# A change to a kernel

A Trainium2 kernel in raw Bass. Each change is traced through the code before it is run; then its result is given, and at the end why.

## The inputs

From the reference program:

~~~python
D_MODEL = 1024
BATCH = 1
SEQ = 1024
DEPTH = 2
GRID_W = 64
CTX_LEN = 256
N_MIXERS = 3
BLOCK = 128
ROPE_THETA = 10000.0
LN_EPS = 1e-5
RMS_EPS = 1e-6
DN_ALPHA = (2.0 * DEPTH) ** 0.25
DN_BETA = (8.0 * DEPTH) ** -0.25
A_HEADS = 16
A_KV_HEADS = 4
A_GROUP = A_HEADS // A_KV_HEADS
A_HEAD_DIM = D_MODEL // A_HEADS
A_WINDOW = 128
A_Q_COLS = A_HEADS * A_HEAD_DIM
A_KV_COLS = A_KV_HEADS * A_HEAD_DIM
A_IN_COLS = A_Q_COLS + 2 * A_KV_COLS
B_HEADS = 16
B_NOPE = 64
B_ROPE = 32
B_V = 64
B_Q_RANK = 512
B_KV_RANK = 256
B_IN_COLS = B_Q_RANK + B_KV_RANK + B_ROPE
C_HEADS = 8
C_HEAD_DIM = D_MODEL // (2 * C_HEADS)
C_V_DIM = 2 * C_HEAD_DIM
C_IN_COLS = 3 * C_HEADS * 2 * C_HEAD_DIM
N_GROUPS = 4
EXPERTS_PER_GROUP = 8
N_EXPERTS = N_GROUPS * EXPERTS_PER_GROUP
TOP_K = 2
D_EXPERT = 512
MOE_BLOCK = 128
N_A = len(range(0, DEPTH, N_MIXERS))
N_B = len(range(1, DEPTH, N_MIXERS))
N_C = len(range(2, DEPTH, N_MIXERS))
kernel_name = "hybrid_interleaved_diffusion_block"
~~~

The reference program's inputs, by name, type and shape:

~~~text
x: float32 [1, 1024, 1024]
c: float32 [1, 1024]
ctx: float32 [1, 256, 1024]
c_ctx: float32 [1024]
ada_w: float32 [2, 1024, 6144]
ada_b: float32 [2, 6144]
ln_mix_g: float32 [2, 1024]
ln_mix_b: float32 [2, 1024]
ln_ffn_g: float32 [2, 1024]
ln_ffn_b: float32 [2, 1024]
win_w_in: float32 [1, 1024, 1536]
win_w_out: float32 [1, 1024, 1024]
win_sink: float32 [1, 16]
mla_w_in: float32 [1, 1024, 800]
mla_q_norm: float32 [1, 512]
mla_kv_norm: float32 [1, 256]
mla_w_uq: float32 [1, 512, 1536]
mla_w_ukv: float32 [1, 256, 2048]
mla_w_out: float32 [1, 1024, 1024]
dif_w_in: float32 [0, 1024, 3072]
dif_lambda: float32 [0, 4, 64]
dif_subln: float32 [0, 128]
dif_w_out: float32 [0, 1024, 1024]
moe_w_grp: float32 [2, 1024, 4]
moe_b_grp: float32 [2, 4]
moe_w_rt: float32 [2, 1024, 32]
moe_b_rt: float32 [2, 32]
moe_w_gate: float32 [2, 32, 1024, 512]
moe_w_up: float32 [2, 32, 1024, 512]
moe_w_down: float32 [2, 32, 512, 1024]
~~~

## The kernel

This version passes the check below. Parts that the changes do not touch are left out, as marked.

~~~python
from contextlib import ExitStack
import numpy as np
import concourse.bass as bass
from concourse import mybir
from concourse.alu_op_type import AluOpType as ALU
F32 = mybir.dt.float32
BF16 = mybir.dt.bfloat16
I32 = mybir.dt.int32
ACT = mybir.ActivationFunctionType
AX = mybir.AxisListType.X
P = 128
D = 1024
KD = D // P
SEQ, CTX = 1024, 256
TALL = SEQ + CTX
NT_X, NT_C = SEQ // P, CTX // P
NT_ALL = NT_X + NT_C
BANK = 512
# ... lines 19 to 21 left out
A_HEADS, A_KV, A_GROUP, A_HD = 16, 4, 4, 64
A_QK_CHUNKS = (A_HEADS + A_KV) * A_HD // P
A_SCALE = A_HD ** -0.5
B_HEADS, B_NOPE, B_ROPE, B_V = 16, 64, 32, 64
B_QR, B_KVR = 512, 256
B_QD = B_NOPE + B_ROPE
# ... lines 28 to 39 left out
    inv = (np.float32(10000.0) ** (-np.arange(0, axis, 2, dtype=np.float32) / np.float32(axis))).astype(np.float32)
# ... lines 41 to 46 left out
    half = axis // 2
# ... lines 48 to 59 left out
        at = sum(x.shape[1] for x in parts)
# ... lines 61 to 91 left out
def bcast_last(ap, n):
    return ap.unsqueeze(2).broadcast_to([ap.shape[0], ap.shape[1], n])
def bcast_mid(ap, n):
    return ap.unsqueeze(1).broadcast_to([ap.shape[0], n, ap.shape[1]])
class Chain:
    def __init__(self, eng, sem, base=0):
        self.eng, self.sem, self.base, self.n = eng, sem, base, 0
# ... lines 99 to 109 left out
    def settle(self, eng):
        eng.sem_inc(Stage.settled, 1)
# ... lines 112 to 124 left out
    def sb(self, name, shape, dt=F32):
        return self.stack.enter_context(self.nc.sbuf_tensor(f"{self.name}_{name}", shape, dt))
    def ps(self, name, shape):
        return self.stack.enter_context(self.nc.psum_tensor(f"{self.name}_ps_{name}", shape, F32))
    def sem(self, name):
        self.used.append(self.stack.enter_context(self.nc.semaphore(f"{self.name}_{name}")))
        return self.used[-1]
    def pool_dma_sem(self, name):
        return Stage.pool_dma.enter_context(self.nc.semaphore(f"{self.name}_{name}"))
    def sems(self, name, n):
        return [self.sem(f"{name}{i}") for i in range(n)]
def stage_mods(nc, io, dr, const):
    PAIRS = 6 * D // BANK // 2
    BUFS = 4
    with Stage(nc, "mods") as st:
        w = [st.sb(f"w{b}", [P, KD, BANK]) for b in range(BUFS)]
        bias = st.sb("bias", [2, 2, 6 * D])
        rows = st.sb("rows", [2, 2, 6 * D])
        c_col = st.sb("c_col", [P, 2, KD])
        s_col = st.sb("s_col", [P, 2, KD])
        ps = [st.ps(f"ps{b}", [P, BANK]) for b in range(BUFS)]
        w_in, ps_full, ps_free = (st.sems(n, BUFS) for n in ("w_in", "ps_full", "ps_free"))
        c_in, bias_in, s_ready, copied, stored = (st.sem(n) for n in ("c_in", "bias_in", "s_ready", "copied", "stored"))
        with nc.Block() as block:
# ... lines 149 to 152 left out
                def load(i, b):
                    src = io["ada_w"][b // 2].rearrange("(p k) n -> p k n", k=KD)
                    sp.dma_start(w[b][:, :, :], src[:, :, bass.ds((i * 2 + b % 2) * BANK, BANK)]).then_inc(w_in[b], 16)
# ... lines 156 to 176 left out
            def _(dve):
# ... lines 178 to 180 left out
                with dve.Fori(0, PAIRS) as i:
                    for b in range(BUFS):
                        at = bass.ds((i * 2 + b % 2) * BANK, BANK)
# ... lines 184 to 197 left out
def stage_transposed(nc, dr, const, hT, layer):
    with Stage(nc, f"tr{layer}") as st:
        x = [st.sb(f"x{b}", [P, D]) for b in range(2)]
        shift = st.sb("shift", [P, 2, KD])
        scale = st.sb("scale", [P, 2, KD])
        scale1 = st.sb("scale1", [P, 2, KD])
        ps = [st.ps(f"ps{b}", [P, 2 * BANK]) for b in range(2)]
        x_in, ps_full, ps_free_a, ps_free_v = (st.sems(n, 2) for n in ("x_in", "ps_full", "ps_free_a", "ps_free_v"))
        m_in, m_ready = st.sem("m_in"), st.sem("m_ready")
        ident = const("ident")
# ... lines 208 to 213 left out
        with nc.Block() as block:
            @block.sync
            def _(sp):
# ... lines 217 to 219 left out
                def load(i, b):
                    sp.dma_start(x[b][:, :], dr["x"][bass.ds((i * 2 + b) * P, P), :]).then_inc(x_in[b], 16)
# ... lines 222 to 228 left out
            def _(pe):
                def turn(i, b, s):
                    pe.wait_ge(x_in[b], 16 * i + 16)
                    pe.wait_ge(ps_free_a[b], i + 1)
                    pe.wait_ge(ps_free_v[b], i + 1)
                    rows = x[b][:, :].rearrange("t (p k) -> t k p", k=KD)
                    for k in range(KD):
                        last = nc.tensor.transpose(ps[b][:, k * P:(k + 1) * P], rows[:, k, :], ident)
                    last.then_inc(ps_full[b], 1)
# ... lines 238 to 251 left out
            def _(dve):
# ... lines 253 to 255 left out
                nc.vector.tensor_scalar(scale1[:, :, :], scale[:, :, :], 1.0, None, ALU.add).then_inc(m_ready, 1)
                dve.wait_ge(m_ready, 1)
                def out(i, b, s):
                    dve.wait_ge(ps_full[b], i + 1)
                    for k in range(KD // 2, KD):
                        last = nc.vector.tensor_scalar(hT[:, k, bass.ds((i * 2 + b) * P, P)], ps[b][:, k * P:(k + 1) * P],
# ... lines 262 to 264 left out
N_CUTS = [(0, BANK), (BANK, BANK), (2 * BANK, CTX)]
def stage_window_qkv(nc, io, dr, const, hT, v_all):
    with Stage(nc, "qkv") as st:
        w = [st.sb(f"w{b}", [P, KD, P]) for b in range(2)]
        wv = st.sb("wv", [P, KD, A_KV * A_HD])
        raw = [st.sb(f"raw{b}", [P, SEQ]) for b in range(2)]
        rawcos = [st.sb(f"rawcos{b}", [P, SEQ]) for b in range(2)]
        rotsin = [st.sb(f"rotsin{b}", [P, SEQ]) for b in range(2)]
        out = [st.sb(f"out{b}", [P, TALL]) for b in range(2)]
        ps = [st.ps(f"ps{n}", [P, BANK]) for n in range(3)]
        ps_rot = [st.ps(f"rot{n}", [P, BANK]) for n in range(2)]
        w_in, cos_ready, out_ready, stored = (st.sems(n, 2) for n in ("w_in", "cos_ready", "out_ready", "stored"))
# ... lines 277 to 283 stand in the diff
        with nc.Block() as block:
            @block.sync
            def _(sp):
                def load(i, b):
                    sp.dma_start(w[b][:, :, :], w_dram[:, :, bass.ds((i * 2 + b) * P, P)]).then_inc(w_in[b], 16)
                def store(i, b):
                    sp.wait_ge(out_ready[b], i + 2)
                    st.settle(sp)
                    sp.wait_ge(copied[2], 2 * i + b + 2)
                    st.settle(sp)
                    sp.dma_start(dr["qkT"][bass.ds((i * 2 + b) * P, P), :], out[b][:, :]).then_inc(stored[b], 16)
                for b in range(2):
                    sp.sem_inc(stored[b], 16)
                    load(0, b)
                sp.dma_start(wv[:, :, :], w_dram[:, :, A_QK_CHUNKS * P:]).then_inc(wv_in, 16)
                sp.wait_ge(zeros_ready, 1)
                y_rows = dr["y"].rearrange("(b p) d -> p b d", p=P)
                sp.dma_start(y_rows, zeros[:, :].unsqueeze(1).broadcast_to([P, y_rows.shape[1], D])).then_inc(zeroed, 16)
# ... lines 302 to 308 left out
                for b in range(2):
                    sp.wait_ge(stored[b], 16 * PAIRS + 16)
                sp.wait_ge(zeroed, 16)
            @block.tensor
            def _(pe):
# ... lines 314 to 329 left out
                pe.wait_ge(wv_in, 16)
                for t in range(NT_ALL):
                    if t < 3:
                        pe.wait_ge(copied[t], 2 * PAIRS + 1)
                    else:
                        pe.wait_ge(v_read, t - 2)
# ... lines 336 to 338 left out
                    last.then_inc(v_full, 1)
            @block.scalar
            def _(act):
                for n in range(3):
                    act.sem_inc(copied[n], 1)
                with act.Fori(0, PAIRS) as i:
                    for b in range(2):
                        act.wait_ge(cos_ready[b], i + 1)
                        for n in range(2):
                            act.wait_ge(rot_full[n], 2 * i + b + 1)
                            act.wait_ge(ps_full[n], 2 * i + b + 1)
                            nc.scalar.activation(raw[b][:, n * BANK:(n + 1) * BANK], ps[n][:, :], ACT.Copy).then_inc(copied[n], 1)
                        act.wait_ge(ps_full[2], 2 * i + b + 1)
                        act.wait_ge(stored[b], 16 * i + 16)
# ... lines 353 to 362 stand in the diff
                    for b in range(2):
                        for n in range(2):
                            pool.wait_ge(copied[n], 2 * i + b + 2)
                        pool.wait_ge(out_ready[b], i + 1)
                        nc.gpsimd.tensor_tensor(rawcos[b][:, :], raw[b][:, :], cos, ALU.mult).then_inc(cos_ready[b], 1)
            @block.vector
            def _(dve):
# ... lines 370 to 372 left out
                with dve.Fori(0, PAIRS) as i:
                    for b in range(2):
# ... lines 375 to 380 left out
                            dve.wait_ge(rotsin_ready[n], 2 * i + b + 2)
                        dve.wait_ge(cos_ready[b], i + 2)
                        dve.wait_ge(stored[b], 16 * i + 16)
# ... lines 384 to 559 stand in the diff
        w = st.sb("w", [P, KD, B_IN])
        x = [st.sb(f"x{b}", [P, D]) for b in range(2)]
        xT = [st.sb(f"xT{b}", [P, KD, P]) for b in range(2)]
        lat = [st.sb(f"lat{b}", [P, B_IN]) for b in range(2)]
        shift, scale, scale1 = (st.sb(n, [P, 2, KD]) for n in ("shift", "scale", "scale1"))
        q_gain, kv_gain = st.sb("q_gain", [P, B_QR // P]), st.sb("kv_gain", [P, B_KVR // P])
        squares = [st.sb(f"squares{n}", [P, BANK]) for n in range(2)]
        sums, mean, root, rstd = (st.sb(n, [P, 2, 2]) for n in ("sums", "mean", "root", "rstd"))
        kcos, ksin = st.sb("kcos", [P, B_ROPE]), st.sb("ksin", [P, B_ROPE])
        ps_x = [st.ps(f"x{b}", [P, 2 * BANK]) for b in range(2)]
        ps_c = st.ps("c", [P, 2 * BANK])
        ps_z = st.ps("z", [P, 2 * BANK])
        x_in = st.sems("x_in", 2)
        w_in, m_in, m_ready = st.sem("w_in"), st.sem("m_in"), st.sem("m_ready")
        turned, xT_a, xT_v, projected, squared, rooted, chain, c_read, c_scaled, lat_full, z_read_a, z_read_v = (
            st.sem(n) for n in ("turned", "xT_a", "xT_v", "projected", "squared", "rooted", "chain", "c_read", "c_scaled", "lat_full", "z_read_a", "z_read_v"))
        ident = const("ident")
# ... lines 577 to 593 left out
        with nc.Block() as block:
            @block.sync
            def _(sp):
# ... lines 597 to 601 left out
                def load(i, b):
                    sp.dma_start(x[b][:, :], dr["x"][bass.ds((i * 2 + b) * P, P), :]).then_inc(x_in[b], 16)
# ... lines 604 to 606 left out
                with sp.Fori(1, NT_ALL // 2) as i:
                    for b in range(2):
                        sp.wait_ge(turned, 2 * i + b - 1)
                        load(i, b)
            @block.tensor
            def _(pe):
                def turn_and_project(i, b, s):
                    t = 2 * i + b
                    rows = x[b][:, :].rearrange("t (p k) -> t k p", k=KD)
# ... lines 616 to 620 left out
                    last.then_inc(turned, 1)
# ... lines 622 to 651 left out
            def _(act):
# ... lines 653 to 656 left out
                def scale_latents(i, b, s):
# ... lines 658 to 660 left out
                    for k in range(KD // 2):
                        last = nc.scalar.activation(xT[b][:, k, :], ps_x[b][:, k * P:(k + 1) * P], ACT.Identity,
                                                    bias=shift[:, s, k:k + 1], scale=scale1[:, s, k:k + 1])
# ... lines 664 to 743 left out
def stage_latent_attention(nc, io, dr, const, cqT, ckvT, kT):
    UN, CH = 8, NT_ALL
    KQ, KV = B_QR // P, B_KVR // P
    VW = B_V + 1
# ... lines 748 to 751 left out
        v_all = st.sb("v_all", [P, NT_ALL, B_HEADS, VW])
# ... lines 753 to 755 left out
        q_round, k_round = st.sb("q_round", [B_QD, SEQ], F32R), st.sb("k_round", [B_QD, TALL], F32R)
        probs = [st.sb(f"probs{b}", [P, CH, BANK]) for b in range(2)]
        top, inv = st.sb("top", [P, UN]), st.sb("inv", [P, 4])
        ps_a = st.ps("a", [P, 3 * BANK])
        ps_b = [st.ps(f"b{n}", [P, BANK]) for n in range(2)]
        ps_o, ps_m = st.ps("o", [P, BANK]), st.ps("m", [P, BANK])
        w_in, wv_in, ones_ready, v_full, v_read = (st.sem(n) for n in ("w_in", "wv_in", "ones_ready", "v_full", "v_read"))
        q_full, k_full, rot_full, q_copied, k_copied, sin_ready, cos_ready, q_ready, rounded = (
            st.sem(n) for n in ("q_full", "k_full", "rot_full", "q_copied", "k_copied", "sin_ready", "cos_ready", "q_ready", "rounded"))
        scored, max_ready, row_full, row_ready, key_scored, exp_done, pv_full, inv_ready, out_done, stored = (
            st.sem(n) for n in ("scored", "max_ready", "row_full", "row_ready", "key_scored", "exp_done", "pv_full", "inv_ready", "out_done", "stored"))
        ident = const("ident")
# ... lines 768 to 783 left out
                def load(h):
                    sp.dma_start(wq[:, :, :], uq[:, :, bass.ds(h * B_QD, B_QD)]).then_inc(w_in, 16)
                    sp.dma_start(wk[:, :, :], ukv_flat[:, :, bass.ds(h * (B_NOPE + B_V), B_NOPE)]).then_inc(w_in, 16)
# ... lines 787 to 881 left out
                def chunk(h, b, half, c):
                    n = 2 * CH * h + CH * half + c
                    if c == 0:
                        pe.wait_ge(row_ready, 2 * h + half + 1)
                    if not (first(h) and half == 0 and c < 2):
                        pe.wait_ge(exp_done, n - 1)
                    nc.tensor.matmul(ps_b[c % 2][:, :], kT[b][:, c * P:(c + 1) * P], qT[b][:, half * BANK:(half + 1) * BANK],
                                     start=True, stop=True).then_inc(key_scored, 1)
                def mix(h, half, s):
                    if s == 0:
                        pe.wait_ge(exp_done, CH * (2 * h + half + 1))
                        if not (first(h) and half == 0):
                            pe.wait_ge(out_done, 2 * h + half)
                    for c in range(CH):
                        last = nc.tensor.matmul(ps_o[:, s * VW:(s + 1) * VW], probs[half][:, c, s * P:(s + 1) * P],
                                                v_all[:, c, bass.ds(h, 1), :].rearrange("p h e -> p (h e)"),
                                                start=(c == 0), stop=(c == CH - 1))
                    if s == 3:
                        last.then_inc(pv_full, 1)
# ... lines 901 to 956 left out
                def exps(h, half):
                    for c in range(CH):
                        act.wait_ge(key_scored, CH * (2 * h + half) + c + 1)
                        nc.scalar.activation(probs[half][:, c, :], ps_b[c % 2][:, :], ACT.Exp, scale=B_SCALE).then_inc(exp_done, 1)
# ... lines 961 to 984 left out
                def finish(h, half):
                    n = 2 * h + half
                    sums = ps_o[:, 0:4 * VW].rearrange("p (s e) -> p s e", e=VW)
                    dve.wait_ge(pv_full, n + 1)
                    nc.vector.reciprocal(inv[:, :], sums[:, :, B_V]).then_inc(inv_ready, 1)
                    dve.wait_ge(inv_ready, n + 1)
                    nc.vector.tensor_tensor(o_all[:, half * 4:half * 4 + 4, bass.ds(h * B_V, B_V)], sums[:, :, 0:B_V],
                                            bcast_last(inv[:, :], B_V), ALU.mult).then_inc(out_done, 1)
# ... lines 993 to 1025 left out
        gate, scale, shift = ([st.sb(f"{n}{s}", [P, D]) for s in range(kinds)] for n in ("gate", "scale", "shift"))
# ... lines 1027 to 1031 left out
        stats, mv, var, rstd, bias = st.sb("stats", [P, 2, 6]), st.sb("mv", [P, 2]), st.sb("var", [P, 1]), st.sb("rstd", [P, 1]), st.sb("bias", [P, 1])
        root = st.sb("root", [P, 1])
        ps_o, ps_y, ps_h = (st.ps(n, [P, 2 * BANK]) for n in ("o", "y", "h"))
# ... lines 1035 to 1040 left out
        ident = const("ident")
        STEPS = 9
# ... lines 1043 to 1066 left out
                def load(i, b):
                    t = bass.ds((i * 2 + b) * P, P)
                    sp.dma_start(o[b][:, :], dr["o"][t, :]).then_inc(o_in[b], 16)
                    sp.dma_start(x[b][:, :], dr["x"][t, :]).then_inc(x_in[b], 16)
                def store(i, b):
                    t = bass.ds((i * 2 + b) * P, P)
                    sp.wait_ge(x_ready, 2 * i + b + 1)
                    sp.dma_start(dr["x"][t, :], xo[b][:, :]).then_inc(x_stored[b], 16)
                    sp.wait_ge(h_ready, 2 * i + b + 1)
                    sp.dma_start(dr["h"][t, :], h[b][:, :]).then_inc(h_stored[b], 16)
# ... lines 1077 to 1215 left out
        diff, ratio, denom, w_first = t1("diff"), t1("ratio"), t1("denom"), t1("w_first")
# ... lines 1217 to 1226 left out
        ps = st.ps("ps", [P, BANK])
        ps_n = st.ps("ps_n", [P, BANK])
        own_sem, exp_ready, exped, both_ready, ranked, routed, zeroed = (
            st.sem(n) for n in ("own", "exp_ready", "exped", "both_ready", "ranked", "routed", "zeroed"))
# ... lines 1231 to 1310 left out
                nc.tensor.matmul(ps[:, 0:tiles * NE], const("before"), flat(both[:, :, :]), start=True, stop=False)
# ... lines 1312 to 1334 left out
        rows = [st.sb(f"rows{b}", [P, D]) for b in range(2)]
# ... lines 1336 to 1340 left out
        ps_g, ps_u, ps_a = (st.ps(n, [P, BANK]) for n in ("g", "u", "a"))
# ... lines 1342 to 1344 left out
        stored = st.sem("stored")
        index_ready, turned, x_read_a, x_read_v, gate_full, up_full, gated, multiplied, a_turned, a_read, y_full, y_read_a, y_read_v = (
            st.sem(n) for n in ("index_ready", "turned", "x_read_a", "x_read_v", "gate_full", "up_full", "gated", "multiplied", "a_turned",
                                "a_read", "y_full", "y_read_a", "y_read_v"))
        ident = const("ident")
# ... lines 1350 to 1367 left out
                def load(i, b):
                    n = 2 * i + b
                    e = sp.value_load(block_info[0:1, bass.ds(n, 1)], min_val=0, max_val=NE - 1)
                    if not isinstance(i, int):
                        sp.wait_ge(up_full, n)
                    sp.dma_start(wg[b][:, :, :], experts("moe_w_gate")[e].rearrange("(p k) n -> p k n", k=KD)).then_inc(g_in[b], 16)
                    sp.dma_start(wu[b][:, :, :], experts("moe_w_up")[e].rearrange("(p k) n -> p k n", k=KD)).then_inc(u_in[b], 16)
                    if not isinstance(i, int):
                        sp.wait_ge(y_full, n - 1)
                    sp.dma_start(wd[b][:, :, :], experts("moe_w_down")[e].rearrange("(p k) n -> p k n", k=KE)).then_inc(d_in[b], 16)
# ... lines 1378 to 1478 left out
def stage_combine(nc, io, dr, const, layer, tiles, weights, slots, out):
    with Stage(nc, f"mix{layer}") as st:
# ... lines 1481 to 1486 left out
        stats, mv, var, root, rstd, bias = (st.sb(n, shape) for n, shape in (
            ("stats", [P, 2, 6]), ("mv", [P, 2]), ("var", [P, 1]), ("root", [P, 1]), ("rstd", [P, 1]), ("bias", [P, 1])))
        x_in, stored = (st.sems(n, 2) for n in ("x_in", "stored"))
        y1_in, y2_in = ([st.pool_dma_sem(f"{n}_in{b}") for b in range(2)] for n in ("first", "second"))
        rows_in, chain, rooted, normed, x_ready = (st.sem(n) for n in ("rows_in", "chain", "rooted", "normed", "x_ready"))
        STEPS = 11
        ROWS_IN = 16 * (2 + kinds)
        with nc.Block() as block:
# ... lines 1495 to 1526 left out
            def _(act):
                for t in range(tiles):
# ... lines 1529 to 1531 left out
                    nc.scalar.activation(xn[:, :], res[:, :], ACT.Identity, bias=bias[:, :], scale=rstd[:, :]).then_inc(normed, 1)
# ... lines 1533 to 1562 left out
def program(nc, io, const_dram, const_cols, result):
    nb = n_blocks(NT_ALL)
    dr = {name: nc.dram_tensor(f"scratch_{name}", shape, dt, kind="Internal").ap() for name, shape, dt in (
        ("x", (TALL, D), F32), ("mod", (2, 2, 6 * D), F32), ("qkT", (A_QK_CHUNKS * P, TALL), F32), ("o", (TALL, D), F32),
        ("h", (TALL, D), F32), ("table", (P * nb, 1), I32), ("y", ((nb + 2) * P, D), F32))}
    def constants(st, names):
        tiles = {n: st.sb(n, [P, const_cols[n][1]]) for n in names}
        loaded = st.sem("loaded")
        with nc.Block() as block:
            @block.sync
            def _(sp):
                for n in names:
                    at, size = const_cols[n]
                    sp.dma_start(tiles[n][:, :], const_dram[:, at:at + size]).then_inc(loaded, 16)
                sp.wait_ge(loaded, 16 * len(names))
        return tiles
    with Stage(nc, "all") as every:
        Stage.settled = every.sem("settled")
        Stage.pool_dma = every.stack
        fixed = constants(every, ["ident", "ones"])
        const = lambda n: fixed[n][:, :]
        stage_mods(nc, io, dr, const)
        def feed_forward(layer, tiles, w_out, out):
            with Stage(nc, f"ff{layer}") as ff:
# ... lines 1587 to 1591 left out
                stage_project_out(nc, io, dr, const, layer, w_out, tiles, logits)
                with Stage(nc, f"routing{layer}") as rt:
                    tables = constants(rt, ["before", "iota_e", "iota_g", "steps", "iota_b", "token"])
                    routing = lambda n: (tables[n] if n in tables else fixed[n])[:, :]
                    stage_route(nc, dr, routing, layer, tiles, logits, weights, slots, block_info, tokens)
# ... lines 1597 to 1603 stand in the diff
                tables = constants(lq, ["rot_a", "cos_a", "sin_a"])
                stage_window_qkv(nc, io, dr, lambda n: tables[n][:, :], hT, v_all)
            with Stage(nc, "layer0_att") as la:
                tables_m = constants(la, ["mask"])
                window = lambda n: (tables_m[n] if n in tables_m else fixed[n])[:, :]
                stage_window_attention(nc, io, dr, window, v_all)
        feed_forward(0, NT_ALL, io["win_w_out"][0], lambda t: dr["x"][t * P:(t + 1) * P, :])
        with Stage(nc, "layer1") as l1:
            tables_b = constants(l1, ["rot_b", "cos_b", "sin_b", "cos_k", "sin_k"])
            latent = lambda n: (tables_b[n] if n in tables_b else fixed[n])[:, :]
            cqT = l1.sb("cqT", [P, B_QR // P, SEQ])
            ckvT = l1.sb("ckvT", [P, B_KVR // P, TALL])
            kT = [l1.sb(f"kT{b}", [B_QD + 1, TALL]) for b in range(2)]
# ... lines 1617 to 1634 left out
~~~

## The check

Each version is built for the chip and then run in the instruction-level simulator with its race detector on. The run must end, and the outputs must be finite and agree with the reference within bounds. A version can fail by a data race, a semaphore race, a deadlock, NaN or inf, wrong values, a read of memory that it has not written, or a refusal by the build. The simulator fills memory that was never written with NaN and refuses most reads of bytes that still belong to an earlier tile. The race detector takes semaphore waits and drains, with what follows from them, as order. Queue order serves between TensorE's matmuls and transposes, except in the row-tile case below; on another engine it does not order a compute instruction's write after an earlier compute instruction's read, whatever the distance. It also counts as data races, when nothing orders them, two engines on one PSUM bank and 32-partition quadrant, reads included; two matmuls from different row tiles of one tiling mode into one bank and quadrant; and two Pool instructions in which different Q7 cores both read or both write the same 16 partitions, the cores being counted from each operand's start partition. A wait on an engine's compute instruction covers its earlier compute instructions. Most reads of SBUF or PSUM bytes last written under another tensor's name are refused, padding included.

## Change 1, to the kernel above

~~~diff
--- before.py
+++ after.py
@@ -277,7 +277,7 @@
         ps_full, copied = (st.sems(n, 3) for n in ("ps_full", "copied"))
         rot_full, rotsin_ready = (st.sems(n, 2) for n in ("rot_full", "rotsin_ready"))
         zeros = st.sb("zeros", [P, D])
-        wv_in, v_full, v_read, zeros_ready, zeroed = (st.sem(n) for n in ("wv_in", "v_full", "v_read", "zeros_ready", "zeroed"))
+        wv_in, v_full, v_read, zeros_ready, ones_ready, zeroed = (st.sem(n) for n in ("wv_in", "v_full", "v_read", "zeros_ready", "ones_ready", "zeroed"))
         cos, sin, rot = const("cos_a"), const("sin_a"), const("rot_a")
         w_dram = io["win_w_in"][0].rearrange("(p k) n -> p k n", k=KD)
         PAIRS = A_QK_CHUNKS // 2
@@ -353,10 +353,12 @@
                         nc.scalar.activation(out[b][:, SEQ:TALL], ps[2][:, 0:CTX], ACT.Copy).then_inc(copied[2], 1)
                 for t in range(NT_ALL):
                     act.wait_ge(v_full, t + 1)
-                    nc.scalar.activation(v_all[:, t, :], ps[t % 3][:, 0:A_KV * A_HD], ACT.Copy).then_inc(v_read, 1)
+                    nc.scalar.activation(v_all[:, t, :, 0:A_HD], ps[t % 3][:, 0:A_KV * A_HD].rearrange("p (h e) -> p h e", e=A_HD), ACT.Copy).then_inc(v_read, 1)
             @block.gpsimd
             def _(pool):
                 nc.gpsimd.memset(zeros[:, :], 0.0).then_inc(zeros_ready, 1)
+                nc.gpsimd.memset(v_all[:, :, :, A_HD:].rearrange("p t h e -> p (t h e)"), 1.0).then_inc(ones_ready, 1)
+                pool.wait_ge(ones_ready, 1)
                 for b in range(2):
                     pool.sem_inc(cos_ready[b], 1)
                 with pool.Fori(0, PAIRS) as i:
@@ -384,176 +386,231 @@
                         nc.vector.tensor_tensor(out[b][:, 0:SEQ], rawcos[b][:, :], rotsin[b][:, :], ALU.add).then_inc(out_ready[b], 1)
 def stage_window_attention(nc, io, dr, const, v_all):
     BLOCKS = NT_ALL
-    STEPS = BLOCKS * A_GROUP
-    W3 = 3 * P
+    PAIR = [(b, blk) for b in range(2) for blk in range(BLOCKS)]
+    STEPS, TURNS = len(PAIR), A_KV // 2
+    HQ, VW = A_GROUP * P, A_HD + 1
+    F32R = mybir.dt.float32r
+    def window(blk):
+        return [t for t in (blk - 1, blk, blk + 1) if 0 <= t < NT_X] if blk < NT_X else []
+    def keys_of(s):
+        return window(PAIR[s][1]) + [NT_X, NT_X + 1]
+    before = [sum(len(keys_of(z)) for z in range(s)) for s in range(STEPS + 1)]
+    CHUNKS = before[STEPS]
     with Stage(nc, "wat") as st:
-        q = st.sb("q", [A_HD, A_GROUP, TALL])
-        k = st.sb("k", [A_HD, TALL])
+        q = [st.sb(f"q{b}", [VW, A_GROUP, TALL]) for b in range(2)]
+        k = [st.sb(f"k{b}", [VW, TALL]) for b in range(2)]
+        q_round = [st.sb(f"q_round{b}", [A_HD, A_GROUP, P], F32R) for b in range(2)]
+        k_round = [st.sb(f"k_round{b}", [A_HD, TALL], F32R) for b in range(2)]
         ident_h, mask_h = st.sb("ident_h", [P, P], BF16), st.sb("mask_h", [P, 2 * P], BF16)
-        sinks, sink, neg_sink = st.sb("sinks", [P, A_HEADS]), st.sb("sink", [P, A_GROUP]), st.sb("neg_sink", [P, A_GROUP])
-        probs = [st.sb(f"probs{b}", [P, W3 + CTX]) for b in range(2)]
-        probsT = [st.sb(f"probsT{b}", [P, W3 + CTX]) for b in range(2)]
-        outs = [st.sb(f"outs{b}", [P, A_GROUP * A_HD]) for b in range(2)]
-        top, neg_max, total, sink_exp, denom, inv = (st.sb(n, [P, 4]) for n in ("top", "neg_max", "total", "sink_exp", "denom", "inv"))
-        ps_s = [st.ps(f"s{b}", [P, 2 * BANK]) for b in range(2)]
-        ps_t = [st.ps(f"t{b}", [P, BANK]) for b in range(2)]
-        ps_o = [st.ps(f"o{b}", [P, BANK]) for b in range(2)]
-        q_in, k_in, sinks_in, sink_ready, const_ready = (st.sem(n) for n in ("q_in", "k_in", "sinks_in", "sink_ready", "const_ready"))
-        scored, top_ready, max_ready, exp_done, sink_exp_done, pv_full, inv_step, out_done = (
-            st.sem(n) for n in ("scored", "top_ready", "max_ready", "exp_done", "sink_exp_done", "pv_full", "inv_step", "out_done"))
-        turned, turned_read = st.sems("turned", 2), st.sems("turned_read", 2)
-        stored = st.sems("stored", 2)
+        sinks, sink_raw = st.sb("sinks", [P, A_HEADS]), st.sb("sink_raw", [P, A_HEADS])
+        probs = [st.sb(f"probs{b}", [P, 5, HQ]) for b in range(2)]
+        outs = [st.sb(f"outs{b}", [P, A_GROUP, A_HD]) for b in range(2)]
+        raw, top, denom, inv = (st.sb(n, [P, A_GROUP]) for n in ("raw", "top", "denom", "inv"))
+        diff, sink_exp = ([st.sb(f"{n}{b}", [P, A_GROUP]) for b in range(4)] for n in ("diff", "sink_exp"))
+        ps_a = [st.ps(f"a{b}", [P, 2 * BANK]) for b in range(2)]
+        ps_b = [st.ps(f"b{b}", [P, BANK]) for b in range(2)]
+        ps_o, ps_m = st.ps("o", [P, BANK]), st.ps("m", [P, BANK])
+        q_in, k_in, stored = (st.sems(n, 2) for n in ("q_in", "k_in", "stored"))
+        sinks_in, sink_ready, ones_ready, const_ready, q_rounded, k_rounded, scored, max_ready, top_ready, diff_ready = (
+            st.sem(n) for n in ("sinks_in", "sink_ready", "ones_ready", "const_ready", "q_rounded", "k_rounded", "scored", "max_ready", "top_ready", "diff_ready"))
+        row_full, row_ready, key_scored, exp_done, sink_exp_done, pv_full, inv_step, out_done = (
+            st.sem(n) for n in ("row_full", "row_ready", "key_scored", "exp_done", "sink_exp_done", "pv_full", "inv_step", "out_done"))
         ident = const("ident")
-        def shape_of(u):
-            blk = u // A_GROUP
-            tiles = [t for t in (blk - 1, blk, blk + 1) if 0 <= t < NT_X] if blk < NT_X else []
-            keys = tiles + [NT_X, NT_X + 1]
-            return blk, tiles, keys, BANK - P * len(tiles), (len(keys) + 1) // 2
         with nc.Block() as block:
             @block.sync
             def _(sp):
                 sp.dma_start(sinks[:, :], io["win_sink"][0].partition_broadcast(P)).then_inc(sinks_in, 16)
                 for b in range(2):
                     sp.sem_inc(stored[b], 16)
-                def load(g):
-                    sp.dma_start(q[:, :, :], dr["qkT"][bass.ds(g * A_GROUP * A_HD, A_GROUP * A_HD), :]
-                                 .rearrange("(h d) t -> d h t", d=A_HD)).then_inc(q_in, 16)
-                    sp.dma_start(k[:, :], dr["qkT"][bass.ds(g * A_HD + A_HEADS * A_HD, A_HD), :]).then_inc(k_in, 16)
-                def store(g):
-                    for blk in range(BLOCKS):
-                        sp.wait_ge(out_done, g * STEPS + A_GROUP * (blk + 1) + 2)
-                        st.settle(sp)
-                        sp.dma_start(dr["o"][blk * P:(blk + 1) * P, bass.ds(g * A_GROUP * A_HD, A_GROUP * A_HD)],
-                                     outs[blk % 2][:, :]).then_inc(stored[blk % 2], 16)
-                load(0)
-                store(0)
-                with sp.Fori(1, A_KV) as g:
-                    sp.wait_ge(scored, g * STEPS)
-                    load(g)
-                    store(g)
-                for b in range(2):
-                    sp.wait_ge(stored[b], 16 * (A_KV * BLOCKS // 2 + 1))
+                def load(i, b):
+                    g = 2 * i + b
+                    sp.dma_start(k[b][0:A_HD, :], dr["qkT"][bass.ds(g * A_HD + A_HEADS * A_HD, A_HD), :]).then_inc(k_in[b], 16)
+                    sp.dma_start(q[b][0:A_HD, :, :], dr["qkT"][bass.ds(g * A_GROUP * A_HD, A_GROUP * A_HD), :]
+                                 .rearrange("(h d) t -> d h t", d=A_HD)).then_inc(q_in[b], 16)
+                def store(i, b):
+                    for s, (b_s, blk) in enumerate(PAIR):
+                        if b_s == b:
+                            sp.wait_ge(out_done, i * STEPS + s + 2)
+                            st.settle(sp)
+                            sp.dma_start(dr["o"][blk * P:(blk + 1) * P, bass.ds((2 * i + b) * A_GROUP * A_HD, A_GROUP * A_HD)],
+                                         outs[s % 2][:, :, :].rearrange("p h e -> p (h e)")).then_inc(stored[s % 2], 16)
+                for b in range(2):
+                    load(0, b)
+                with sp.Fori(0, TURNS - 1) as i:
+                    for b in range(2):
+                        store(i, b)
+                        load(i + 1, b)
+                for b in range(2):
+                    store(TURNS - 1, b)
+                for b in range(2):
+                    sp.wait_ge(stored[b], 16 * (TURNS * STEPS // 2 + 1))
             @block.gpsimd
             def _(pool):
-                nc.gpsimd.tensor_copy(ident_h[:, :], ident).then_inc(const_ready, 1)
-                nc.gpsimd.tensor_copy(mask_h[:, :], const("mask")).then_inc(const_ready, 1)
+                nc.gpsimd.memset(k[0][A_HD:VW, :], 1.0).then_inc(ones_ready, 1)
+                pool.wait_ge(ones_ready, 1)
+                nc.gpsimd.memset(k[1][A_HD:VW, :], 1.0).then_inc(ones_ready, 1)
+                pool.wait_ge(ones_ready, 2)
+                with pool.Fori(0, TURNS) as i:
+                    for b in range(2):
+                        pool.wait_ge(k_in[b], 16 * i + 16)
+                        pool.wait_ge(scored, i * STEPS * A_GROUP + 2 * A_GROUP)
+                        st.settle(pool)
+                        nc.gpsimd.tensor_copy(k_round[b][:, :], k[b][0:A_HD, :]).then_inc(k_rounded, 1)
+                        pool.wait_ge(q_in[b], 16 * i + 16)
+                        for s, (b_s, blk) in enumerate(PAIR):
+                            if b_s == b:
+                                pool.wait_ge(scored, (i * STEPS + s + 1) * A_GROUP)
+                                st.settle(pool)
+                                nc.gpsimd.tensor_copy(q_round[s % 2][:, :, :], q[b][0:A_HD, :, blk * P:(blk + 1) * P]).then_inc(q_rounded, 1)
             @block.tensor
             def _(pe):
+                pe.sem_inc(scored, 2 * A_GROUP)
                 pe.sem_inc(pv_full, 2)
-                pe.sem_inc(turned[0], 2)
-                pe.sem_inc(turned[1], 2)
+                pe.wait_ge(ones_ready, 2)
                 pe.wait_ge(const_ready, 2)
-                with pe.Fori(0, A_KV) as g:
-                    def scores(u):
-                        blk, tiles, keys, at, _ = shape_of(u)
-                        s = ps_s[u % 2]
-                        qb = q[:, u % A_GROUP, blk * P:(blk + 1) * P]
-                        pe.wait_ge(exp_done, g * STEPS + u + 1)
+                with pe.Fori(0, TURNS) as i:
+                    def scores(s, h):
+                        b, blk = PAIR[s]
+                        tiles = window(blk)
+                        at = BANK - P * len(tiles)
+                        u = A_GROUP * (i * STEPS + s) + h
+                        if h == 0:
+                            pe.wait_ge(q_rounded, i * STEPS + s + 1)
+                            pe.wait_ge(k_rounded, 2 * i + b + 1)
+                        pe.wait_ge(max_ready, u + 1)
+                        qb, a = q_round[s % 2][:, h, :], ps_a[h % 2]
                         if tiles:
-                            nc.tensor.matmul(s[:, at:BANK], qb, k[:, tiles[0] * P:(tiles[-1] + 1) * P], start=True, stop=False)
-                            for t, m in ((blk - 1, 0), (blk + 1, 1)):
-                                if t in tiles:
-                                    c = at + (t - tiles[0]) * P
-                                    nc.tensor.matmul(s[:, c:c + P], ident_h[:, :], mask_h[:, m * P:(m + 1) * P],
-                                                     start=False, stop=(t == tiles[-1]) or blk == NT_X - 1)
-                        nc.tensor.matmul(s[:, BANK:BANK + CTX], qb, k[:, SEQ:TALL], start=True, stop=True).then_inc(scored, 1)
-                    def turn(u):
-                        _, _, keys, _, cut = shape_of(u)
-                        pe.wait_ge(exp_done, g * STEPS + u + 3)
-                        for half, cs in ((0, range(0, cut)), (1, range(cut, len(keys)))):
-                            pe.wait_ge(turned_read[half], g * STEPS + u + 1)
-                            for c in cs:
-                                last = nc.tensor.transpose(ps_t[half][:, (c - cs[0]) * P:(c - cs[0] + 1) * P],
-                                                           probs[u % 2][:, c * P:(c + 1) * P], ident)
-                            last.then_inc(turned[half], 1)
-                    def mix(u):
-                        _, _, keys, _, _ = shape_of(u)
-                        for half in range(2):
-                            pe.wait_ge(turned_read[half], g * STEPS + u + 2)
-                        pe.wait_ge(out_done, g * STEPS + u + 1)
+                            nc.tensor.matmul(a[:, at:BANK], qb, k_round[b][:, tiles[0] * P:(tiles[-1] + 1) * P], start=True, stop=False)
+                            masked = [(t, m) for t, m in ((blk - 1, 0), (blk + 1, 1)) if t in tiles]
+                            for t, m in masked:
+                                c = at + (t - tiles[0]) * P
+                                nc.tensor.matmul(a[:, c:c + P], ident_h[:, :], mask_h[:, m * P:(m + 1) * P],
+                                                 start=False, stop=(t, m) == masked[-1])
+                        nc.tensor.matmul(a[:, BANK:BANK + CTX], qb, k_round[b][:, SEQ:TALL], start=True, stop=True).then_inc(scored, 1)
+                    def rows(s):
+                        pe.wait_ge(top_ready, i * STEPS + s + 1)
+                        pe.wait_ge(row_ready, i * STEPS + s + 1)
+                        for h in range(A_GROUP):
+                            last = nc.tensor.transpose(ps_m[0:1, h * P:(h + 1) * P], top[:, h:h + 1], ident)
+                        last.then_inc(row_full, 1)
+                    def chunk(s, c):
+                        b, blk = PAIR[s]
+                        t = keys_of(s)[c]
+                        n = before[s] + c
+                        if c == 0:
+                            pe.wait_ge(q_in[b], 16 * i + 16)
+                            pe.wait_ge(row_ready, i * STEPS + s + 2)
+                        pe.wait_ge(exp_done, i * CHUNKS + n + 1)
+                        mask = {blk - 1: 1, blk + 1: 0}.get(t) if t < NT_X and blk < NT_X else None
+                        last = nc.tensor.matmul(ps_b[n % 2][:, :], k[b][:, t * P:(t + 1) * P], q[b][:, :, blk * P:(blk + 1) * P],
+                                                start=True, stop=mask is None)
+                        if mask is not None:
+                            last = nc.tensor.matmul(ps_b[n % 2][:, :].rearrange("p (h q) -> p h q", h=A_GROUP), ident_h[:, :],
+                                                    bcast_mid(mask_h[:, mask * P:(mask + 1) * P], A_GROUP), start=False, stop=True)
+                        last.then_inc(key_scored, 1)
+                    def mix(s, h):
+                        b, _ = PAIR[s]
+                        keys = keys_of(s)
+                        if h == 0:
+                            pe.wait_ge(exp_done, i * CHUNKS + before[s + 1] + 2)
+                            pe.wait_ge(out_done, i * STEPS + s + 1)
                         for c, t in enumerate(keys):
-                            last = nc.tensor.matmul(ps_o[u % 2][:, 0:A_HD], probsT[u % 2][:, c * P:(c + 1) * P],
-                                                    v_all[:, t, bass.ds(g * A_HD, A_HD)], start=(c == 0), stop=(c == len(keys) - 1))
-                        last.then_inc(pv_full, 1)
-                    pe.wait_ge(q_in, 16 * g + 16)
-                    pe.wait_ge(k_in, 16 * g + 16)
-                    scores(0)
-                    for u in range(STEPS):
-                        if u + 1 < STEPS:
-                            scores(u + 1)
-                        if u:
-                            mix(u - 1)
-                        turn(u)
-                    mix(STEPS - 1)
+                            last = nc.tensor.matmul(ps_o[:, h * VW:(h + 1) * VW], probs[s % 2][:, c, h * P:(h + 1) * P],
+                                                    v_all[:, t, bass.ds(2 * i + b, 1), :].rearrange("p h e -> p (h e)"),
+                                                    start=(c == 0), stop=(c == len(keys) - 1))
+                        if h == A_GROUP - 1:
+                            last.then_inc(pv_full, 1)
+                    for h in range(A_GROUP):
+                        scores(0, h)
+                    rows(0)
+                    for s in range(STEPS):
+                        more, earlier = s + 1 < STEPS, s > 0
+                        n = len(keys_of(s))
+                        chunk(s, 0)
+                        if more:
+                            scores(s + 1, 0)
+                            scores(s + 1, 1)
+                        if earlier:
+                            mix(s - 1, 0)
+                        chunk(s, 1)
+                        if more:
+                            scores(s + 1, 2)
+                        if earlier:
+                            mix(s - 1, 1)
+                        if n > 2:
+                            chunk(s, 2)
+                        if more:
+                            scores(s + 1, 3)
+                        if earlier:
+                            mix(s - 1, 2)
+                        for c in range(3, n):
+                            chunk(s, c)
+                        if more:
+                            rows(s + 1)
+                        if earlier:
+                            mix(s - 1, 3)
+                    for h in range(A_GROUP):
+                        mix(STEPS - 1, h)
             @block.scalar
             def _(act):
                 act.sem_inc(exp_done, 2)
-                act.sem_inc(turned_read[0], 1)
-                act.wait_ge(sinks_in, 16)
-                with act.Fori(0, A_KV) as g:
-                    act.wait_ge(out_done, g * STEPS + 2)
-                    nc.scalar.activation(sink[:, :], sinks[:, bass.ds(g * A_GROUP, A_GROUP)], ACT.Copy).then_inc(sink_ready, 1)
-                    nc.scalar.activation(neg_sink[:, :], sinks[:, bass.ds(g * A_GROUP, A_GROUP)], ACT.Copy, scale=-1.0).then_inc(sink_ready, 1)
-                    act.wait_ge(sink_ready, 2 * g + 2)
-                    def exps(u):
-                        blk, tiles, keys, at, _ = shape_of(u)
-                        j = u % 4
-                        act.wait_ge(turned[1], g * STEPS + u + 1)
-                        act.wait_ge(max_ready, g * STEPS + u + 1)
-                        nc.scalar.activation(probs[u % 2][:, 0:len(keys) * P], ps_s[u % 2][:, at:BANK + CTX], ACT.Exp,
-                                             bias=neg_max[:, j:j + 1], scale=A_SCALE, accum_out=total[:, j:j + 1]).then_inc(exp_done, 1)
-                        nc.scalar.activation(sink_exp[:, j:j + 1], sink[:, u % A_GROUP:u % A_GROUP + 1], ACT.Exp,
-                                             bias=neg_max[:, j:j + 1]).then_inc(sink_exp_done, 1)
-                    def read(u):
-                        cut = shape_of(u)[4]
-                        act.wait_ge(turned[0], g * STEPS + u + 3)
-                        act.wait_ge(pv_full, g * STEPS + u + 1)
-                        nc.scalar.activation(probsT[u % 2][:, 0:cut * P], ps_t[0][:, 0:cut * P], ACT.Copy).then_inc(turned_read[0], 1)
-                    exps(0)
-                    for u in range(STEPS):
-                        if u + 1 < STEPS:
-                            exps(u + 1)
-                        read(u)
+                nc.scalar.activation(ident_h[:, :], ident, ACT.Copy).then_inc(const_ready, 1)
+                nc.scalar.activation(mask_h[:, :], const("mask"), ACT.Copy).then_inc(const_ready, 1)
+                with act.Fori(0, TURNS) as i:
+                    def sink_part(s):
+                        act.wait_ge(diff_ready, i * STEPS + s + 1)
+                        nc.scalar.activation(sink_exp[s % 4][:, :], diff[s % 4][:, :], ACT.Exp, scale=A_SCALE).then_inc(sink_exp_done, 1)
+                    sink_part(0)
+                    for s in range(STEPS):
+                        act.wait_ge(pv_full, i * STEPS + s + 1)
+                        for c in range(len(keys_of(s))):
+                            n = before[s] + c
+                            act.wait_ge(key_scored, i * CHUNKS + n + 1)
+                            nc.scalar.activation(probs[s % 2][:, c, :], ps_b[n % 2][:, :], ACT.Exp, scale=A_SCALE).then_inc(exp_done, 1)
+                        if s + 1 < STEPS:
+                            sink_part(s + 1)
             @block.vector
             def _(dve):
-                dve.sem_inc(out_done, 2)
-                dve.sem_inc(turned_read[1], 1)
-                with dve.Fori(0, A_KV) as g:
-                    dve.wait_ge(sink_ready, 2 * g + 2)
-                    def maxima(u):
-                        _, _, _, at, _ = shape_of(u)
-                        j = u % 4
-                        dve.wait_ge(scored, g * STEPS + u + 1)
-                        nc.vector.tensor_reduce(top[:, j:j + 1], ps_s[u % 2][:, at:BANK + CTX], AX, ALU.max).then_inc(top_ready, 1)
-                        dve.wait_ge(top_ready, g * STEPS + u + 1)
-                        nc.vector.tensor_scalar(neg_max[:, j:j + 1], top[:, j:j + 1], -A_SCALE,
-                                                neg_sink[:, u % A_GROUP:u % A_GROUP + 1], ALU.mult, ALU.min).then_inc(max_ready, 1)
-                    def read(u):
-                        _, _, keys, _, cut = shape_of(u)
-                        dve.wait_ge(turned[1], g * STEPS + u + 3)
-                        dve.wait_ge(pv_full, g * STEPS + u + 1)
-                        nc.vector.tensor_copy(probsT[u % 2][:, cut * P:len(keys) * P],
-                                              ps_t[1][:, 0:(len(keys) - cut) * P]).then_inc(turned_read[1], 1)
-                    def finish(u):
-                        blk, h, j = u // A_GROUP, u % A_GROUP, u % 4
-                        n = 2 * (g * STEPS + u)
-                        dve.wait_ge(sink_exp_done, g * STEPS + u + 1)
-                        nc.vector.tensor_tensor(denom[:, j:j + 1], total[:, j:j + 1], sink_exp[:, j:j + 1], ALU.add).then_inc(inv_step, 1)
+                dve.sem_inc(out_done, 1)
+                dve.sem_inc(max_ready, 2)
+                dve.sem_inc(row_ready, 1)
+                dve.wait_ge(sinks_in, 16)
+                nc.vector.tensor_scalar(sink_raw[:, :], sinks[:, :], 1.0 / A_SCALE, None, ALU.mult).then_inc(sink_ready, 1)
+                dve.wait_ge(sink_ready, 1)
+                with dve.Fori(0, TURNS) as i:
+                    def maxima(s):
+                        b, blk = PAIR[s]
+                        at = BANK - P * len(window(blk))
+                        for h in range(A_GROUP):
+                            dve.wait_ge(scored, A_GROUP * (i * STEPS + s) + h + 1 + 2 * A_GROUP)
+                            nc.vector.tensor_reduce(raw[:, h:h + 1], ps_a[h % 2][:, at:BANK + CTX], AX, ALU.max).then_inc(max_ready, 1)
+                        sink_g = sink_raw[:, bass.ds((2 * i + b) * A_GROUP, A_GROUP)]
+                        dve.wait_ge(max_ready, A_GROUP * (i * STEPS + s + 1) + 2)
+                        nc.vector.tensor_tensor(top[:, :], raw[:, :], sink_g, ALU.max).then_inc(top_ready, 1)
+                        dve.wait_ge(top_ready, i * STEPS + s + 1)
+                        nc.vector.tensor_tensor(diff[s % 4][:, :], sink_g, top[:, :], ALU.subtract).then_inc(diff_ready, 1)
+                        dve.wait_ge(q_in[b], 16 * i + 16)
+                        dve.wait_ge(row_full, i * STEPS + s + 1)
+                        nc.vector.tensor_scalar(q[b][A_HD:VW, :, blk * P:(blk + 1) * P], ps_m[0:1, :].rearrange("p (h q) -> p h q", h=A_GROUP),
+                                                -1.0, None, ALU.mult).then_inc(row_ready, 1)
+                    def finish(s):
+                        sums = ps_o[:, 0:A_GROUP * VW].rearrange("p (h e) -> p h e", e=VW)
+                        n = 2 * (i * STEPS + s)
+                        dve.wait_ge(sink_exp_done, i * STEPS + s + 1)
+                        dve.wait_ge(pv_full, i * STEPS + s + 3)
+                        nc.vector.tensor_tensor(denom[:, :], sums[:, :, A_HD], sink_exp[s % 4][:, :], ALU.add).then_inc(inv_step, 1)
                         dve.wait_ge(inv_step, n + 1)
-                        nc.vector.reciprocal(inv[:, j:j + 1], denom[:, j:j + 1]).then_inc(inv_step, 1)
+                        nc.vector.reciprocal(inv[:, :], denom[:, :]).then_inc(inv_step, 1)
                         dve.wait_ge(inv_step, n + 2)
-                        dve.wait_ge(pv_full, g * STEPS + u + 3)
-                        if h == 0:
-                            dve.wait_ge(stored[blk % 2], 16 * (g * (BLOCKS // 2) + blk // 2) + 16)
-                        nc.vector.tensor_scalar(outs[blk % 2][:, h * A_HD:(h + 1) * A_HD], ps_o[u % 2][:, 0:A_HD],
-                                                inv[:, j:j + 1], None, ALU.mult).then_inc(out_done, 1)
+                        dve.wait_ge(stored[s % 2], 16 * (i * (STEPS // 2) + s // 2) + 16)
+                        nc.vector.tensor_tensor(outs[s % 2][:, :, :], sums[:, :, 0:A_HD], bcast_last(inv[:, :], A_HD),
+                                                ALU.mult).then_inc(out_done, 1)
                     maxima(0)
-                    for u in range(STEPS):
-                        if u + 1 < STEPS:
-                            maxima(u + 1)
-                        read(u)
-                        if u:
-                            finish(u - 1)
+                    for s in range(STEPS):
+                        if s + 1 < STEPS:
+                            maxima(s + 1)
+                        if s:
+                            finish(s - 1)
                     finish(STEPS - 1)
 def stage_latents(nc, io, dr, const, cqT, ckvT, kT):
     with Stage(nc, "lat") as st:
@@ -1597,7 +1654,7 @@
                 stage_experts(nc, io, dr, const, layer, tiles, block_info, tokens)
                 stage_combine(nc, io, dr, const, layer, tiles, weights, slots, out)
         with Stage(nc, "layer0") as l0:
-            v_all = l0.sb("v_all", [P, NT_ALL, A_KV * A_HD])
+            v_all = l0.sb("v_all", [P, NT_ALL, A_KV, A_HD + 1])
             with Stage(nc, "layer0_qkv") as lq:
                 hT = lq.sb("hT", [P, KD, TALL])
                 stage_transposed(nc, dr, const, hT, 0)
~~~

### Trace

1. Hunks in order.
 - qkv semaphores: adds `ones_ready`.
 - qkv ACT/Pool: `v_all` writes go to columns 0:64 per head; Pool memsets column 64 to 1.0.
 - Window attention is rewritten: `q`, `k` with a 65th row, F32R `q_round`/`k_round`, keys-by-queries `probs`, PSUM `ps_a` (2×2 banks), `ps_b` (2×1), `ps_o`, `ps_m`, and a new semaphore set. Four groups become TURNS=2 turns of STEPS=20 steps.
 - `v_all` becomes [128, 10, 4, 65].

2. Space. PSUM: 4+2+1+1 = 8 banks, exactly all. SBUF per partition in "wat": `q` 40960, `k` 10240, `q_round` 4096, `k_round` 10240, `probs` 20480, `outs` 2048, `v_all` 10400 bytes, far below the limit.

3. qkv. ACT writes elements 0:64 of each 65, Pool element 64; they are disjoint. Does anything read column 64 unwritten? Pool's `pool.wait_ge(ones_ready, 1)` follows its memset, and the reader is in a later stage. The memset covers 10·4 elements at step 65. Closed, granted that the rearrange over a size-one `e` merges, a builder matter not printed.

4. Arithmetic. `k` row 64 is 1 and `q` row 64 is -top, so a chunk gives score − top, and `ACT.Exp, scale=A_SCALE` gives the shifted exponent. `sink_raw` is sink/scale, top is its maximum with `raw`, and `sink_exp` is exp((sink_raw−top)·scale). The ones column gives the sum. `PAIR[s]` supplies b and blk; group 2i+b indexes `sink_raw`, `v_all` and `dr["o"]` alike. The F32R scores only choose the shift, so their rounding cancels. The masks exchange numbers (`blk - 1: 1, blk + 1: 0`): with keys on rows the previous block needs the transpose of mask 0. For a symmetric window of 128 that is key ≥ query, which is mask 1 as laid out for the next block. The mask table itself is left out.

5. `ps_a`. PE waits `max_ready >= u + 1` with bias 2: u=2 needs 3, which is reduce 0; u=80 (turn 1) needs reduces 0 to 78. That is the previous user of the same buffer each time. DVE waits `scored` with bias 8: s=0, h=0 needs 9, the first matmul. The reduce reads `at:768`, all written: tiles fill `at:512`, context 512:768. A context block has at=512. No conflict.

6. Rounding on Pool. `q_round[s % 2]` at s=2 waits `scored >= 12`, so scores(0) is complete. At i=1, `k_round` waits 88, all 80 matmuls of turn 0. PE waits both `q_rounded` and `k_rounded`. Does the Pool core rule bite? The two memsets start at partition 64, the copies at 0; `pool.wait_ge(ones_ready, 1)` and `2` separate them. All later Pool operands start at partition 0. Closed.

7. Is `k_in` missing from PE's `chunk`? It waits only `q_in`. But Pool waited `k_in[b]` before the `k_round` copy, and `scores` waited `k_rounded`. Row 64 comes from the memsets, covered by `pe.wait_ge(ones_ready, 2)`; `q` row 64 by `row_ready >= i*STEPS + s + 2` with bias 1, the row of step s.

8. `ps_m`. rows(s) waits `row_ready >= s+1`, row s−1 read out; DVE waits `row_full`. `ps_b`: CHUNKS = 2·(4+6·5+4+2+2) = 84, even, so the parity n%2 carries over turns. chunk n waits `exp_done >= n+1` with bias 2, exp n−2. Closed.

9. `probs` and `ps_o`. exps(s) waits `pv_full >= s+1`, bias 2, so mix(s−2) has ended. mix(s) waits all exps of s by `before[s + 1] + 2` and finish(s−1) by `out_done >= s+1`. finish(s) waits `pv_full >= s+3`. Four groups share the bank of `ps_o`, each complete before the next `start`; per the Trainium skill's PSUM page a start clears bits, not data, so earlier sums stay.

10. DVE write after read on one engine. `top` at s+1 is written after diff(s) read it: is that ordered? diff(s) is not waited on directly, but `dve.wait_ge(max_ready, A_GROUP * (i * STEPS + s + 1) + 2)` waits for later DVE reduces, which cover it. PE's read of `top` is covered by `row_full`. `raw` is covered by the `top_ready` wait. `denom` is covered by `inv_step` n+2, and `inv` by n+1, which comes after the earlier output.

11. Four-deep buffers. `sink_exp` at s+4 is written in ACT's trip s+3 after `pv_full` shows mix(s+1), which waited finish(s). For the next turn's s=0 the last reader is finish(16); ACT's trip 19 saw mix(17). `diff` at s: DVE earlier passed finish(s−3), which saw sink_part(s−3). Closed.

12. Reloads. `load(1, 0)` follows `out_done >= 11`, finish(9): behind it stand mix(9), chunk(9), scores(9) and Pool's copies. DVE's row 64 writes of turn 1 wait `q_in >= 32`, after that load. `load(1, 1)` follows finish(19). Turn 1 of `outs`: s=0 waits 16·10+16 = 176, ten stores of that parity. The last wait is 16·21, 20 stores plus the bias.

13. Deadlock in a middle step s. PE's mix(s−1, 0) needs finish(s−2), which DVE does after maxima(s), needing rows(s) from PE's step s−1. scores(s+1, 2) needs reduces that follow finish(s−2), needing mix(s−2, 3), also at the end of step s−1, and sink_part(s−2). rows(s+1) precedes mix(s−1, 3), and DVE's maxima(s+1) needs that row before finish(s−1). ACT's sink_part(s+1) follows exps(s), which need chunks issued before rows. With n=2 no third chunk is issued or awaited. At the end mix(19) needs finish(18) with no maxima in front. No cycle.

14. Operand legality. DVE reads at most one PSUM tensor per instruction; Pool touches none; matmul outputs are at most 512 columns in one bank. The chunk matmul has a 2-D output of 512 and a moving operand [65, 4, 128], while the mask matmul reshapes its output to three dimensions. Whether the builder compares shapes or only element counts is not printed; the counts agree. Operands at K=64, 65 and 128 all start at partition 0, so no two different row tiles of one mode meet in a bank.

15. Semaphores. Each awaited one has one incrementing engine or its own DMA stream; the biases are `sem_inc` on that same engine, and for `stored` on the queue that issues the DMAs.

16. Forecast: no fault found. The riskiest new access is the DVE write of `top` over the read by diff(s), closed by the `max_ready` wait. The remaining doubt is the builder's view of the mixed-rank matmul.

Verdict before the run: it passes the check (chance of passing: 77 in 100).

### Result

The version passed the check.

## Why change 1 passed

A near version failed with a data race:

~~~text
RaceCondition: Single-core race (core 0)
READ(wat_sink_exp0) without proper synchronization with prior op WRITE(wat_sink_exp0) which is Activation instruction #99, but this READ is only synchronized with Activation instructions through #96.
Prior Instruction I-3163 : ACT Activation wait:S[wat_diff_ready]>=R[Activation_tmp_3160] out=[dt.float32@wat_sink_exp0_set:[[4, 128], [1, 4]]] in=[dt.float32@wat_diff0_set:[[4, 128], [1, 4]], 0, 0.125, 0] func=ActivationFunctionType.Exp  update:S[wat_sink_exp_done]++1
[cut]
~~~

From that version to this one (the hunks that bear on the fault; one other is left out):

~~~diff
--- before.py
+++ after.py
@@ -407,5 +407,5 @@
         outs = [st.sb(f"outs{b}", [P, A_GROUP, A_HD]) for b in range(2)]
         raw, top, denom, inv = (st.sb(n, [P, A_GROUP]) for n in ("raw", "top", "denom", "inv"))
-        diff, sink_exp = ([st.sb(f"{n}{b}", [P, A_GROUP]) for b in range(2)] for n in ("diff", "sink_exp"))
+        diff, sink_exp = ([st.sb(f"{n}{b}", [P, A_GROUP]) for b in range(4)] for n in ("diff", "sink_exp"))
         ps_a = [st.ps(f"a{b}", [P, 2 * BANK]) for b in range(2)]
         ps_b = [st.ps(f"b{b}", [P, BANK]) for b in range(2)]
@@ -560,5 +560,5 @@
                     def sink_part(s):
                         act.wait_ge(diff_ready, i * STEPS + s + 1)
-                        nc.scalar.activation(sink_exp[s % 2][:, :], diff[s % 2][:, :], ACT.Exp, scale=A_SCALE).then_inc(sink_exp_done, 1)
+                        nc.scalar.activation(sink_exp[s % 4][:, :], diff[s % 4][:, :], ACT.Exp, scale=A_SCALE).then_inc(sink_exp_done, 1)
                     sink_part(0)
                     for s in range(STEPS):
@@ -597,7 +597,7 @@
                         sums = ps_o[:, 0:A_GROUP * VW].rearrange("p (h e) -> p h e", e=VW)
                         n = 2 * (i * STEPS + s)
+                        dve.wait_ge(sink_exp_done, i * STEPS + s + 1)
                         dve.wait_ge(pv_full, i * STEPS + s + 3)
-                        dve.wait_ge(sink_exp_done, i * STEPS + s + 1)
-                        nc.vector.tensor_tensor(denom[:, :], sums[:, :, A_HD], sink_exp[s % 2][:, :], ALU.add).then_inc(inv_step, 1)
+                        nc.vector.tensor_tensor(denom[:, :], sums[:, :, A_HD], sink_exp[s % 4][:, :], ALU.add).then_inc(inv_step, 1)
                         dve.wait_ge(inv_step, n + 1)
                         nc.vector.reciprocal(inv[:, :], denom[:, :]).then_inc(inv_step, 1)
~~~

The easiest break was reuse of `sink_exp`. DVE issues `maxima(s + 1)` before `finish(s - 1)`, so the `diff_ready` increment for step s+2 comes before `finish(s)` reads its sink term. ACT may therefore run `sink_part(s+2)` first. With two buffers that write lands in the slot `finish(s)` still needs, and `dve.wait_ge(sink_exp_done, ...)` only asks for the older write.

The near message fits. `finish(s)` also waits `pv_full` for `mix(s, 3)`, issued after the last chunk of step s+1. That chunk waits the exp two before it, which leaves two exps and then `sink_part(s+2)`: the gap from #96 to #99. The pair is likely `finish(0)` against `sink_part(2)`; the message does not name the step.

With `range(4)` and `s % 4`, the next writer is `sink_part(s+4)`. Its wait on `diff_ready` needs a DVE instruction issued after `finish(s)`. ACT's `pv_full >= s+4` in trip s+3 also shows `mix(s+1)`, which waited for `finish(s)`. STEPS is 20, divisible by 4, so slots carry over turns.

The rule, from the check's text, is that waits with what follows from them give order. Exchanging the two waits in `finish` adds no order, since both still precede the read.

The trace in hindsight. The forecast was right. Step 11 decided it: trip s+3 waits `pv_full >= s+4`, less the bias of 2, so s+2 mixes, through `mix(s+1)`; that one waited `out_done >= s+2`, less 1, so through `finish(s)`. At the turn, `mix(17)` implies `finish(16)`. Both recount correctly.

Step 16 ranks `top` as the riskiest access, while the near run failed on `sink_exp`, which step 11 had closed.

Steps 3 and 14 left the builder's rearrange and the mixed-rank matmul open, and step 4 rested on the left-out mask table. The pass settles these for the check; their behaviour on a chip is not run.

To carry over. When a software-pipelined loop starts a producer for step s+2 before step s is consumed, count the buffers against the consumer's place in its own queue. A wait for the older write does not hold back the next writer of that slot.
